# A change to a kernel

A Trainium2 kernel in Tile. Each change is traced through the code before it is run; then its result is given, and at the end why.

## The inputs

From the reference program:

~~~python
D_MODEL = 2048
BATCH = 1
SEQ = 256
DEPTH = 1
GRID_W = 64
CTX_LEN = 256
DA_HEADS = 8
DA_HEAD_DIM = 64
DA_V = 2 * DA_HEAD_DIM
MLA_HEADS = 8
MLA_Q_RANK = 512
MLA_KV_RANK = 256
MLA_NOPE = 128
MLA_ROPE = 64
MLA_V = 128
MLA_SCALE = (MLA_NOPE + MLA_ROPE) ** -0.5
ROPE_DIM = 64
ROPE_THETA = 10000.0
FFN_HIDDEN = -(-8 * D_MODEL // (3 * 256)) * 256
Q_BLOCK = 128
EPS = 1e-6
DA_Q_W = DA_HEADS * 2 * DA_HEAD_DIM
DA_K_W = DA_HEADS * 2 * DA_HEAD_DIM
DA_V_W = DA_HEADS * DA_V
_IN_SIZES = (DA_Q_W, DA_K_W, DA_V_W, MLA_Q_RANK, MLA_KV_RANK, MLA_ROPE, D_MODEL, D_MODEL)
_IN_SPLITS = tuple(sum(_IN_SIZES[:i + 1]) for i in range(len(_IN_SIZES) - 1))
IN_W = sum(_IN_SIZES)
kernel_name = "hybrid_diffattn_mla_gated_dit_block"
_drawn_inputs = setup_inputs
def setup_inputs(seed: int = 0) -> dict:
    key = jax.random.key(seed)
    ks = jax.random.split(key, 22)
    f32 = jnp.float32
    def w(k, shape, fan_in):
        return jax.random.normal(k, shape, f32) * fan_in ** -0.5
    def gain(k, shape):
        return 1.0 + 0.02 * jax.random.normal(k, shape, f32)
    return {
        "x": jax.random.normal(ks[0], (BATCH, SEQ, D_MODEL), f32),
        "c": jax.random.normal(ks[1], (BATCH, D_MODEL), f32),
        "ctx": jax.random.normal(ks[2], (BATCH, CTX_LEN, D_MODEL), f32),
        "c_ctx": jax.random.normal(ks[3], (D_MODEL,), f32),
        "w_ada": w(ks[4], (DEPTH, D_MODEL, 6 * D_MODEL), D_MODEL),
        "b_ada": 0.01 * jax.random.normal(ks[5], (DEPTH, 6 * D_MODEL), f32),
        "norm1_g": gain(ks[6], (DEPTH, D_MODEL)),
        "norm2_g": gain(ks[7], (DEPTH, D_MODEL)),
        "w_in": w(ks[8], (DEPTH, D_MODEL, IN_W), D_MODEL),
        "da_lambda": 0.1 * jax.random.normal(ks[9], (DEPTH, 4, DA_HEAD_DIM), f32),
        "da_subln_g": gain(ks[10], (DEPTH, DA_V)),
        "mla_q_norm_g": gain(ks[11], (DEPTH, MLA_Q_RANK)),
        "mla_kv_norm_g": gain(ks[12], (DEPTH, MLA_KV_RANK)),
        "w_uq": w(ks[13], (DEPTH, MLA_Q_RANK, MLA_HEADS * (MLA_NOPE + MLA_ROPE)), MLA_Q_RANK),
        "w_ukv": w(ks[14], (DEPTH, MLA_KV_RANK, MLA_HEADS * (MLA_NOPE + MLA_V)), MLA_KV_RANK),
        "w_o_da": w(ks[15], (DEPTH, DA_HEADS * DA_V, D_MODEL), DA_HEADS * DA_V),
        "w_o_mla": w(ks[16], (DEPTH, MLA_HEADS * MLA_V, D_MODEL), MLA_HEADS * MLA_V),
        "w_out": w(ks[17], (DEPTH, D_MODEL, D_MODEL), D_MODEL),
        "w_ffn_gate": w(ks[18], (DEPTH, D_MODEL, FFN_HIDDEN), D_MODEL),
        "w_ffn_up": w(ks[19], (DEPTH, D_MODEL, FFN_HIDDEN), D_MODEL),
        "w_ffn_down": w(ks[20], (DEPTH, FFN_HIDDEN, D_MODEL), FFN_HIDDEN),
        "final_norm_g": gain(ks[21], (D_MODEL,)),
    }
def setup_inputs(seed=0):
    import zlib
    import numpy as np
    out = dict(_drawn_inputs(seed))
    spreads = {}
    factors = {'b_ada': 3.789,
     'norm1_g': 8.0,
     'norm2_g': 3.873,
     'da_lambda': 8.0,
     'da_subln_g': 24.118,
     'mla_q_norm_g': 8.0,
     'mla_kv_norm_g': 8.0,
     'final_norm_g': 7.496}
    for name, (base, spread) in spreads.items():
        noise = np.random.default_rng([zlib.crc32(name.encode()), seed]).standard_normal(out[name].shape)
        drawn = base * np.exp(spread * noise) if base else spread * noise
        out[name] = __import__('jax').numpy.asarray(drawn.astype(out[name].dtype))
    for name, factor in factors.items():
        out[name] = (out[name] * factor).astype(out[name].dtype)
    return out
~~~

## The kernel

This version passes the check below.

~~~python
import math
from contextlib import ExitStack
from itertools import chain
import numpy as np
import concourse.bass as bass
import concourse.tile as tile
from concourse import mybir
from concourse._compat import with_exitstack
F32 = mybir.dt.float32
F32R = mybir.dt.float32r
AF = mybir.ActivationFunctionType
ALU = mybir.AluOpType
AX = mybir.AxisListType
PSUM = bass.MemoryType.PSUM
P = 128
D = 2048
KT = D // P
NTOK = 256
NH = 8
FFN = 5632
FT = FFN // P
EPS = 1e-6
LAM_INIT = 0.8 - 0.6 * math.exp(-0.0)
MLA_SCALE = 192 ** -0.5
DA_SCALE = 64 ** -0.5
ORDER = "k0 k1 q0 q1 a0 a1 k2 q2 a2 a3 k3 q3 a4 a5 a6 a7"
NCONST = 256 + 256
def _consts():
    nf = 16
    inv = (np.float32(10000.0) ** (-np.arange(nf, dtype=np.float32) / np.float32(nf))).astype(np.float32)
    t = np.arange(NTOK)
    row = (t // 64).astype(np.float32)
    col = (t % 64).astype(np.float32)
    out = np.zeros((P, NCONST), np.float32)
    for p in range(P):
        d = p % 64
        ang = (row if d < 32 else col) * inv[d % 16]
        out[p, :256] = np.cos(ang)
        out[p, 256:512] = np.sin(ang) * (-1.0 if d % 32 < 16 else 1.0)
    return out
def _tokens_last(inputs):
    return np.ascontiguousarray(np.concatenate([inputs["x"][0].T, inputs["ctx"][0].T], axis=1))
def _columns(inputs):
    out = np.zeros((P, 352), np.float32)
    at = 0
    for v in (inputs["c"], inputs["c_ctx"], inputs["norm1_g"], inputs["norm2_g"], inputs["mla_kv_norm_g"],
              inputs["mla_q_norm_g"], inputs["da_subln_g"]):
        v = v.reshape(-1, P).T
        out[:, at : at + v.shape[1]] = v
        at += v.shape[1]
    out[:, 128:224] = inputs["b_ada"].reshape(-1, P).T
    out[:, 224:352] = np.eye(P, dtype=np.float32)
    return out
@with_exitstack
def kernel_body(
    ctx: ExitStack,
    tc: tile.TileContext,
    xt, vecs, w_ada, b_ada, w_in, da_lambda, w_uq, w_ukv, w_o_da, w_o_mla, w_out, w_gate, w_up, w_down,
    final_g, consts, out,
):
    nc = tc.nc
    w_ada, w_in, w_uq, w_ukv = w_ada[0], w_in[0], w_uq[0], w_ukv[0]
    w_o_da, w_o_mla, w_out = w_o_da[0], w_o_mla[0], w_out[0]
    w_gate, w_up, w_down = w_gate[0], w_up[0], w_down[0]
    out = out[0]
    def pool(name, bufs=1, space=None, side=None):
        st = ExitStack()
        kw = {}
        if space is not None:
            kw["space"] = space
        if side is not None:
            kw["side"] = side
        pl = st.enter_context(tc.tile_pool(name=name, bufs=bufs, reuse_waits="tile", **kw))
        return pl, st.close
    const, _c0 = pool("const")
    ctx.callback(_c0)
    stream, _c1 = pool("stream")
    ctx.callback(_c1)
    pacc, _c2 = pool("pacc", space=PSUM)
    ctx.callback(_c2)
    def acc(name):
        return pacc.tile([P, 512], F32, tag="acc", name=name, bufs=4)
    def ps_s(name):
        return pacc.tile([P, 512], F32, tag="s", name=name, bufs=2)
    def ps_x(name):
        return pacc.tile([P, 512], F32, tag="x", name=name, bufs=2)
    uid = [0]
    def nm(s):
        uid[0] += 1
        return f"{s}{uid[0]}"
    class Acc:
        def __init__(self, t):
            self.t = t
            self.lead = None
        def mm(self, region, lhsT, rhs, last=False):
            key = id(region)
            if self.lead is None:
                self.lead = key
                nc.tensor.matmul(region, lhsT, rhs, start=True, stop=last)
            else:
                nc.tensor.matmul(region, lhsT, rhs, start=False, stop=last, skip_group_check=key != self.lead)
    def load_w(src, a, n):
        raw = stream.tile([P, 1024], F32, tag="raw", name=nm("raw"), bufs=5)
        v = raw[:, : a * n].rearrange("p (a n) -> p a n", a=a)
        nc.sync.dma_start(out=v, in_=src)
        return v
    def split_w(v, a, n):
        wh = stream.tile([P, 1024], F32R, tag="wh", name=nm("wh"), bufs=3)
        wl = stream.tile([P, 1024], F32R, tag="wl", name=nm("wl"), bufs=3)
        h = wh[:, : a * n].rearrange("p (a n) -> p a n", a=a)
        l = wl[:, : a * n].rearrange("p (a n) -> p a n", a=a)
        nc.scalar.copy(h, v)
        nc.vector.tensor_sub(l, v, h.bitcast(F32))
        return h, l
    def wunit(w, k0, a, c0, n):
        src = w[k0 * P : (k0 + a) * P, c0 : c0 + n].rearrange("(a p) n -> p a n", p=P)
        return split_w(load_w(src, a, n), a, n)
    def group_t(w, c0, n, nkt, acts, name, ups=2, tick=None, stagger=1):
        mt = n // P
        nb = len(acts)
        per = 2 // nb
        banks = [Acc(acc(nm(name))) for _ in range(max(1, mt // per))]
        regs = {}
        for m in range(mt):
            for b in range(nb):
                o = ((m % per) * nb + b) * 256
                regs[m, b] = banks[m // per].t[:, o : o + 256]
        nu = nkt // ups
        def part(u, h, l, ms):
            for k in range(ups):
                for m in ms:
                    for b, (ah, al) in enumerate(acts):
                        banks[m // per].mm(regs[m, b], h[:, k, m * P : (m + 1) * P], ah(u * ups + k))
                        banks[m // per].mm(regs[m, b], h[:, k, m * P : (m + 1) * P], al(u * ups + k))
            for k in range(ups):
                for m in reversed(ms):
                    for b, (ah, al) in reversed(list(enumerate(acts))):
                        banks[m // per].mm(regs[m, b], l[:, k, m * P : (m + 1) * P], ah(u * ups + k),
                                           last=u == nu - 1 and k == ups - 1)
        held = []
        for u in range(nu):
            h, l = wunit(w, u * ups, ups, c0, n)
            if u < nu - stagger:
                part(u, h, l, list(range(mt)))
            else:
                held.append((u, h, l))
            if tick is not None:
                tick()
        for m in range(0, mt, per):
            for u, h, l in held:
                part(u, h, l, list(range(m, min(m + per, mt))))
        return [b.t for b in banks]
    def group_b(w, c0, n, nkt, toks, name, ups=2, tick=None, stagger=0):
        nt = len(toks)
        per = 512 // n
        banks = [Acc(acc(nm(name))) for _ in range(nt // per)]
        regs = [banks[t // per].t[:, (t % per) * n : (t % per) * n + n] for t in range(nt)]
        nu = nkt // ups
        def part(u, h, l, order):
            for k in range(ups):
                kt = u * ups + k
                for t in order:
                    ah, al = toks[t]
                    banks[t // per].mm(regs[t], ah(kt), h[:, k, :])
                    banks[t // per].mm(regs[t], al(kt), h[:, k, :])
            for k in range(ups):
                kt = u * ups + k
                for t in reversed(order):
                    banks[t // per].mm(regs[t], toks[t][0](kt), l[:, k, :],
                                       last=u == nu - 1 and k == ups - 1)
        held = []
        for u in range(nu):
            h, l = wunit(w, u * ups, ups, c0, n)
            if u < nu - stagger:
                part(u, h, l, list(range(nt)))
            else:
                held.append((u, h, l))
            if tick is not None:
                tick()
        for t in range(nt):
            for u, h, l in held:
                part(u, h, l, [t])
        return [b.t for b in banks]
    cols = const.tile([P, 352], F32, name="cols")
    nc.scalar.dma_start(out=cols, in_=vecs)
    cst = const.tile([P, NCONST], F32, name="cst")
    cosT, sinT = cst[:, :256], cst[:, 256:512]
    ident = cols[:, 224:352]
    ones = const.tile([P, P], F32, name="ones")
    nc.vector.memset(ones, 1.0)
    mhalf = const.tile([P, 1], F32, name="mhalf")
    nc.vector.memset(mhalf, -0.5)
    epsc = const.tile([P, 1], F32, name="epsc")
    nc.vector.memset(epsc, EPS)
    silu = nc.scalar.activation(cols[:, :32], cols[:, :32], AF.Silu)
    n1g, n2g = cols[:, 32:48], cols[:, 48:64]
    kvg, qg, subg = cols[:, 64:66], cols[:, 66:70], cols[:, 70:71]
    bcol = cols[:, 128:224]
    nc.vector.tensor_scalar_mul(subg, subg, 1.0 - LAM_INIT)
    b1 = const.tile([P, 16], F32, name="b1")
    nc.vector.tensor_scalar_add(b1, bcol[:, 16:32], 1.0)
    ls = const.tile([P, 4], F32, name="ls")
    setup = stream.tile([P, 1024], F32, tag="wl", name="setup", bufs=3)
    lamb, lj = setup[:, 0:256], setup[:, 512:576]
    nc.scalar.dma_start(
        out=lamb, in_=da_lambda.rearrange("a f d -> (a f d)").partition_broadcast(P))
    for i in range(2):
        nc.vector.tensor_tensor_reduce(
            lj, lamb[:, i * 128 : i * 128 + 64], lamb[:, i * 128 + 64 : i * 128 + 128],
            op0=ALU.mult, op1=ALU.add, scale=1.0, scalar=0.0, accum_out=ls[:, i : i + 1])
    with tc.issue_after(silu.ins):
        nc.scalar.preload_act_table_set("natural_log_exp_and_others")
    nc.scalar.activation(ls[:, 0:2], ls[:, 0:2], AF.Exp)
    nlam = ls[:, 2:3]
    nc.vector.tensor_sub(nlam, ls[:, 1:2], ls[:, 0:1])
    nc.vector.tensor_scalar_add(nlam, nlam, -LAM_INIT)
    right, close_right = pool("right", side="right")
    hl = [right.tile([P, KT, 256], F32R, name=f"hl{i}") for i in range(2)]
    hcp, close_hc = pool("hcp", side="right")
    hc = [hcp.tile([P, KT, 256], F32R, name=f"hc{i}") for i in range(2)]
    xp, close_x = pool("xp", side="right")
    xnT = xp.tile([P, KT, 512], F32, name="xnT")
    c32 = xp.tile([P, KT, 32], F32, name="c32")
    nc.gpsimd.memset(c32, 0.0)
    nc.vector.tensor_copy(c32[:, :, 0:2], cols[:, 0:32].rearrange("p (v k) -> p k v", v=2))
    srp, close_sr = pool("srp", side="right")
    def rstd_col(dst, ssq, n):
        nc.vector.tensor_scalar(dst, ssq, 1.0 / n, EPS, op0=ALU.mult, op1=ALU.add)
        nc.gpsimd.tensor_tensor(dst, dst, mhalf, op=ALU.pow)
    kvp, close_kv = pool("kvp")
    ckvn = [kvp.tile([P, 2, 512], F32R, name=f"ckvn{i}") for i in range(2)]
    krn = [kvp.tile([P, 512], F32R, name=f"krn{i}") for i in range(2)]
    def newton(y, q, ps, n):
        nc.scalar.activation(y, ps, AF.Ln, bias=epsc, scale=1.0 / n)
        nc.scalar.activation(y, y, AF.Exp, scale=-0.5)
        nc.scalar.activation(q, y, AF.Square)
        nc.vector.scalar_tensor_tensor(q, ps, n * EPS, q, op0=ALU.add, op1=ALU.mult)
        nc.vector.tensor_scalar(q, q, -0.5 / n, 1.5, op0=ALU.mult, op1=ALU.add)
        nc.vector.tensor_mul(y, y, q)
    xsum = xp.tile([P, 1024], F32, name="xsum")
    for u in range(8):
        rs = slice(u * 2 * P, (u + 1) * 2 * P)
        xu = xnT[:, 2 * u : 2 * u + 2, :]
        nc.sync.dma_start(out=xu, in_=xt[rs, :].rearrange("(a p) n -> p a n", p=P))
        xu = xu.rearrange("p a n -> p (a n)")
        if u == 0:
            nc.scalar.activation(xsum, xu, AF.Square)
        else:
            sq = stream.tile([P, 1024], F32, tag="wh", name=nm("sq"), bufs=3)
            nc.scalar.activation(sq, xu, AF.Square)
            nc.vector.tensor_add(xsum, xsum, sq)
    ps = acc(nm("ps"))
    for i in range(2):
        nc.tensor.matmul(ps, ones, xsum[:, i * 512 : (i + 1) * 512], start=i == 0, stop=i == 1)
    rb = xsum[:, :512]
    newton(rb, xsum[:, 512:], ps, D)
    pgb = ps_x("pgb")
    g0 = [Acc(acc(nm("g0_"))) for _ in range(4)] + [Acc(ps_s(nm("g0_"))) for _ in range(2)] + [Acc(ps_x("g0_x"))]
    g0r = [(b.t[:, :256], b.t[:, 256:]) for b in g0]
    modc = xp.tile([P, KT, 2, 2], F32, name="modc")
    modr = xp.tile([P, 2, 2, 2], F32, name="modr")
    queue, last_load = [], [None]
    def pop(n):
        for f in queue[:n]:
            f()
        del queue[:n]
    bg = [iter(())]
    def tick():
        next(bg[0], None)
    def every(n):
        calls = [0]
        def f():
            calls[0] += 1
            if calls[0] % n == 0:
                tick()
        return f
    def drain():
        for _ in bg[0]:
            pass
    def mod_gemv(fb):
        for kt in (2 * fb, 2 * fb + 1):
            nc.vector.tensor_mul(xnT[:, kt, :], xnT[:, kt, :], rb)
        vs = {}
        for u in range(8):
            if fb == 0 and u >= 5:
                raw = stream.tile([P, 1024], F32, tag="raw", name=nm("raw"), bufs=5)
            else:
                raw = srp.tile([P, 1024], F32, tag="sraw", name=nm("sraw"), bufs=9)
            v = raw.rearrange("p (a s n) -> p a s n", a=2, s=2)
            for s in range(2):
                last_load[0] = nc.sync.dma_start(
                    out=v[:, :, s, :],
                    in_=w_ada[u * 2 * P : (u * 2 + 2) * P, s * D + fb * 256 : s * D + fb * 256 + 256]
                    .rearrange("(a p) n -> p a n", p=P))
            for a in range(2):
                vs[u * 2 + a] = v[:, a, :, :]
            if u % 2:
                for kt in range(u * 2 - 2, u * 2 + 2):
                    j = kt % 4
                    nc.tensor.matmul(pgb[32 * j : 32 * j + 32, :], c32[:, kt, :], vs[kt],
                                     start=kt < 4, stop=kt >= 12, tile_position=(0, 32 * j))
                if u == 1:
                    pop(max(0, len(queue) - 84))
                elif u < 7:
                    pop(22)
                else:
                    pop(10)
        res = xp.tile([P, 512], F32, tag="res", name=nm("res"), bufs=1)
        nc.scalar.copy(res, pgb)
        for j in range(4):
            nc.tensor.transpose(pgb[:, j * P : (j + 1) * P], res[:, j * P : (j + 1) * P], ident)
        pop(10)
        nc.vector.tensor_reduce(
            modr, pgb.rearrange("p (s i g v) -> p s i v g", s=2, i=2, g=4)[:, :, :, 0:2, :], axis=AX.X, op=ALU.add)
        for i in range(2):
            kt = fb * 2 + i
            nc.vector.tensor_scalar(modc[:, kt, 0, :], modr[:, 0, i, :], bcol[:, kt : kt + 1], None, op0=ALU.add)
            nc.vector.tensor_scalar(modc[:, kt, 1, :], modr[:, 1, i, :], b1[:, kt : kt + 1],
                                    n1g[:, kt : kt + 1], op0=ALU.add, op1=ALU.mult)
            for v, hh in enumerate((hl, hc)):
                sh, sc = modc[:, kt, 0, v : v + 1], modc[:, kt, 1, v : v + 1]
                xv = xnT[:, kt, v * 256 : v * 256 + 256]
                nc.scalar.activation(hh[0][:, kt, :], xv, AF.Identity, bias=sh, scale=sc)
                nc.vector.tensor_scalar(xv, xv, sc, sh, op0=ALU.mult, op1=ALU.add)
                nc.vector.tensor_sub(hh[1][:, kt, :], xv, hh[0][:, kt, :].bitcast(F32))
        queue.extend(first_group(fb))
    def first_group(fb):
        k0 = fb * 2
        rs = slice(k0 * P, (k0 + 2) * P)
        v = load_w(w_in[rs, 3584:3904].rearrange("(a p) n -> p a n", p=P), 2, 320)
        wh = stream.tile([P, 1024], F32R, tag="wh", name=nm("wh"), bufs=3)
        wl = stream.tile([P, 1024], F32R, tag="wl", name=nm("wl"), bufs=3)
        h1 = wh[:, :768].rearrange("p (a n) -> p a n", a=2)
        l1 = wl[:, :768].rearrange("p (a n) -> p a n", a=2)
        nc.scalar.copy(h1[:, :, :320], v)
        nc.vector.tensor_sub(l1[:, :, :320], v, h1[:, :, :320].bitcast(F32))
        nc.scalar.copy(h1[:, :, 320:], h1[:, :, 256:320].bitcast(F32))
        nc.scalar.copy(l1[:, :, 320:], l1[:, :, 256:320].bitcast(F32))
        h2, l2 = split_w(load_w(w_in[rs, 1024:1536].rearrange("(a p) n -> p a n", p=P), 2, 512), 2, 512)
        def cut(i, n):
            return (h1, l1)[i][:, :, n * P : (n + 1) * P] if n < 3 else (h2, l2)[i][:, :, (n - 3) * P : (n - 2) * P]
        wide = {0: 3, 1: 4, 2: 0, 3: 1, 4: 5, 5: 2, 6: 6}
        todo = []
        def put(bank, reg, l, r, last=False):
            todo.append(lambda: g0[bank].mm(reg, l, r, last=last))
        def one(m, a):
            kt = k0 + a
            end = kt == KT - 1
            w = cut(0, wide[m])[:, a, :]
            for b, hh in enumerate((hl, hc)):
                put(m, g0r[m][b], w, hh[0][:, kt, :])
                put(m, g0r[m][b], w, hh[1][:, kt, :])
            for b, hh in reversed(list(enumerate((hl, hc)))):
                put(m, g0r[m][b], cut(1, wide[m])[:, a, :], hh[0][:, kt, :], end)
        if fb < 7:
            for ms in ((2, 3, 5), (0, 1, 4, 6)):
                for a in range(2):
                    for m in ms:
                        one(m, a)
        else:
            for m in (0, 1, 5, 2, 3, 4, 6):
                for a in range(2):
                    one(m, a)
        return todo
    with tc.manual_schedule(engines={mybir.EngineType.PE}):
        for fb in range(8):
            mod_gemv(fb)
        pop(len(queue))
    with tc.issue_after(last_load[0].ins):
        nc.sync.dma_start(out=cst, in_=consts)
    close_sr()
    close_x()
    gcol = const.tile([P, 3, KT], F32, name="gcol")
    def gemv(chunk, sink):
        for hf in range(2):
            a = const.tile([P, 1024], F32, tag="gacc", name=nm("gacc"), bufs=1)
            c0 = chunk * D + hf * 1024
            for kt in range(KT):
                raw = stream.tile([P, 1024], F32, tag="raw", name=nm("raw"), bufs=5)
                nc.sync.dma_start(out=raw, in_=w_ada[kt * P : (kt + 1) * P, c0 : c0 + 1024])
                if kt == 0:
                    nc.vector.tensor_scalar_mul(a, raw, cols[:, kt : kt + 1])
                else:
                    nc.vector.scalar_tensor_tensor(a, raw, cols[:, kt : kt + 1], a, op0=ALU.mult, op1=ALU.add)
                if kt < KT - 1:
                    yield
            yield from sink(hf, a)
    def to_cols(dst, chunk):
        def sink(hf, a):
            ps = ps_x(nm("gs"))
            for j in range(4):
                nc.tensor.matmul(ps[32 * j : 32 * j + 32, :256], ones[:, :32], a[:, j * 256 : (j + 1) * 256],
                                 start=True, stop=True, tile_position=(0, 32 * j))
            nc.scalar.copy(a[:, :256], ps[:, :256])
            yield
            for b in range(2):
                nc.tensor.transpose(ps[:, 256 + b * P : 256 + (b + 1) * P], a[:, b * P : (b + 1) * P], ident)
            cs = slice(chunk * KT + hf * 8, chunk * KT + hf * 8 + 8)
            nc.vector.tensor_add(dst[:, hf * 8 : hf * 8 + 8].rearrange("p (j b) -> p j b", j=4),
                                 ps[:, 256:].rearrange("p (b j r) -> p j b r", b=2, j=4)[:, :, :, 0],
                                 bcol[:, cs].rearrange("p (j b) -> p j b", j=4))
            yield
        return sink
    g1c, sh2c, sc2c = gcol[:, 0, :], gcol[:, 1, :], gcol[:, 2, :]
    tp, close_tp = pool("tp")
    def t512(name="t"):
        return tp.tile([P, 512], F32, tag="t", name=nm(name), bufs=5)
    def t256(name="r"):
        return tp.tile([P, 256], F32, tag="r", name=nm(name), bufs=3)
    def col2(name="c"):
        return tp.tile([P, 2], F32, tag="c", name=nm(name), bufs=8)
    shuf = [i ^ 16 for i in range(32)]
    def split(hi, lo, src, scale=None):
        if scale is None:
            nc.scalar.copy(hi, src)
            nc.vector.tensor_sub(lo, src, hi.bitcast(F32))
        else:
            nc.scalar.mul(hi, src, scale)
            nc.vector.scalar_tensor_tensor(lo, src, scale, hi.bitcast(F32), op0=ALU.mult, op1=ALU.subtract)
    def rope_sum(src):
        rot, u = t256(), t256()
        nc.vector.stream_shuffle(rot, src, mask=shuf)
        nc.vector.tensor_mul(u, src, cosT)
        nc.vector.tensor_mul(rot, rot, sinT)
        nc.vector.tensor_add(u, u, rot)
        return u
    def rope(src, hi, lo, scale=None):
        split(hi, lo, rope_sum(src), scale)
    def rstd_rows(ps, n, width):
        mk = t512 if width > 256 else t256
        y, q = mk()[:, :width], mk()[:, :width]
        newton(y, q, ps, n)
        return y
    def act_t(pair):
        return (lambda kt: pair[0][:, kt, :], lambda kt: pair[1][:, kt, :])
    def act_tok(pair, t):
        return (lambda kt: pair[0][:, kt, t * P : (t + 1) * P], lambda kt: pair[1][:, kt, t * P : (t + 1) * P])
    LAT, CTX = act_t(hl), act_t(hc)
    TOKS4 = [act_tok(hl, 0), act_tok(hl, 1), act_tok(hc, 0), act_tok(hc, 1)]
    oTp, close_oT = pool("oT")
    oTa = [oTp.tile([P, NH, 256], F32R, name=f"oTa{i}") for i in range(2)]
    g0s = [b.t for b in g0]
    def evac_latent():
        pq = ps_x(nm("pq"))
        for i in range(2):
            sq = t512()
            nc.scalar.activation(sq, g0s[2 + i], AF.Square)
            nc.tensor.matmul(pq, ones, sq, start=i == 0, stop=i == 1)
        y = rstd_rows(pq, 256, 512)
        for i in range(2):
            t = t512()
            nc.vector.scalar_tensor_tensor(t, g0s[2 + i], kvg[:, i : i + 1], y, op0=ALU.mult, op1=ALU.mult)
            split(ckvn[0][:, i, :], ckvn[1][:, i, :], t)
        rope(g0s[5][:, :256], krn[0][:, :256], krn[1][:, :256])
        split(krn[0][:, 256:], krn[1][:, 256:], g0s[5][:, 256:])
    kp, close_kp = pool("kp")
    HALVES = ((slice(0, 64), slice(64, 128)), (slice(64, 128), slice(0, 64)))
    def evac_dk(ps):
        ks = [kp.tile([P, 512], F32R, tag=f"dk{i}", name=nm("dk"), bufs=4) for i in range(2)]
        u = rope_sum(ps[:, :256])
        for i, (own, other) in enumerate(HALVES):
            split(ks[i][own, 256:], ks[i][other, 256:], ps[own, 256:])
        for i, (own, other) in enumerate(HALVES):
            split(ks[i][own, :256], ks[i][other, :256], u[own, :])
        return ks
    def evac_dq(ps):
        r = []
        for j in range(2):
            qd = [kp.tile([P, 256], F32R, tag=f"dq{i}", name=nm("dq"), bufs=2) for i in range(2)]
            ql = kp.tile([P, 256], F32R, tag="dql", name=nm("dql"), bufs=2)
            u = rope_sum(ps[:, j * 256 : j * 256 + 256])
            for i, (own, other) in enumerate(HALVES):
                split(qd[i][own, :], ql[own, :], u[own, :], DA_SCALE)
                nc.scalar.mul(qd[i][other, :], u[own, :], DA_SCALE)
            r.append((qd, ql))
        return r
    def evac_dv(banks):
        r = []
        for i in range(2):
            vh = kp.tile([P, 4, P], F32R, tag="dvh", name=nm("dvh"), bufs=3)
            vl = kp.tile([P, 4, P], F32R, tag="dvl", name=nm("dvl"), bufs=3)
            for b in range(2):
                src = banks[b].rearrange("p (t n) -> p t n", t=2)[:, :, i * P : (i + 1) * P]
                split(vh[:, 2 * b : 2 * b + 2, :], vl[:, 2 * b : 2 * b + 2, :], src)
            r.append((vh, vl))
        return r
    def smax(ps, e, s):
        m = col2()
        nc.vector.tensor_reduce(m[:, 0:1], ps, axis=AX.X, op=ALU.max, negate=True)
        nc.scalar.activation(e, ps, AF.Exp, bias=m[:, 0:1], scale=1.0, accum_out=s)
    def pt_out(a, ph, pl, qt):
        pt = ps_x(nm("pt"))
        for j in range(4):
            nc.tensor.transpose(pt[:, j * P : (j + 1) * P], a[:, j * P : (j + 1) * P], ident)
        v = pt.rearrange("p (j q) -> p j q", j=4)
        split(ph[:, :, qt * P : (qt + 1) * P], pl[:, :, qt * P : (qt + 1) * P], v)
    def ptile():
        return (tp.tile([P, 4, 256], F32R, tag="ph", name=nm("ph"), bufs=2),
                tp.tile([P, 4, 256], F32R, tag="pl", name=nm("pl"), bufs=2))
    def av(vh, vl, ph, pl):
        po = ps_x(nm("po"))
        o = po[:, :256]
        for j in range(4):
            nc.tensor.matmul(o, vh[:, j, :], ph[:, j, :], start=j == 0, stop=False)
            nc.tensor.matmul(o, vl[:, j, :], ph[:, j, :], start=False, stop=False)
            nc.tensor.matmul(o, vh[:, j, :], pl[:, j, :], start=False, stop=j == 3)
        return po
    def mm3(o, l, r, start, stop):
        nc.tensor.matmul(o, l[0], r[0], start=start, stop=False)
        nc.tensor.matmul(o, l[0], r[1], start=False, stop=False)
        nc.tensor.matmul(o, l[1], r[0], start=False, stop=stop)
    def da_attention(h, q, k, v):
        ph, pl = ptile()
        for qt in range(2):
            e, s = [], col2()
            for i in range(2):
                ps = ps_s(nm("ps"))
                pr = slice(64 * i, 64 * i + 64)
                qs = slice(qt * P, (qt + 1) * P)
                nc.tensor.matmul(ps, q[0][i][:, qs], k[i], start=True, stop=False)
                nc.tensor.matmul(ps, q[1][pr, qs], k[i][pr, :], start=False, stop=True)
                ei = t512()
                smax(ps, ei, s[:, i : i + 1])
                e.append(ei)
            r = col2()
            nc.vector.reciprocal(r, s)
            nc.vector.tensor_mul(r[:, 1:2], r[:, 1:2], nlam)
            nc.scalar.mul(e[0], e[0], r[:, 0:1])
            nc.vector.scalar_tensor_tensor(e[0], e[1], r[:, 1:2], e[0], op0=ALU.mult, op1=ALU.add)
            pt_out(e[0], ph, pl, qt)
        po = av(v[0], v[1], ph, pl)
        sq = t256()
        nc.scalar.activation(sq, po[:, :256], AF.Square)
        nc.tensor.matmul(po[:, 256:], ones, sq, start=True, stop=True)
        y = rstd_rows(po[:, 256:], P, 256)
        nc.vector.scalar_tensor_tensor(y, po[:, :256], subg, y, op0=ALU.mult, op1=ALU.mult)
        split(oTa[0][:, h, :], oTa[1][:, h, :], y)
    bg[0] = chain(gemv(2, to_cols(g1c, 2)), gemv(4, to_cols(sc2c, 4)), gemv(3, to_cols(sh2c, 3)))
    for p in range(4):
        if p == 0:
            dk = [evac_dk(g0s[i]) for i in (0, 1)]
            evac_latent()
            dk += [evac_dk(g0s[i]) for i in (4, 6)]
        elif p == 1:
            dk = dk[2:]
        else:
            dk = [evac_dk(b) for b in group_t(w_in, 1024 + p * 256, 256, KT, [LAT, CTX], "dk", ups=4, tick=tick)]
        dq = evac_dq(group_t(w_in, p * 256, 256, KT, [LAT], "dq", ups=4)[0])
        dv = evac_dv(group_b(w_in, 2048 + p * 256, 256, KT, TOKS4, "dv", ups=4, tick=tick))
        for i in range(2):
            da_attention(2 * p + i, dq[i], dk[i], dv[i])
    close_kp()
    close_hc()
    oTbp, close_oTb = pool("oTbp")
    oTb = [oTbp.tile([P, NH, 256], F32R, name=f"oTb{i}") for i in range(2)]
    qp, close_qp = pool("qp")
    cq = group_t(w_in, 3072, 512, KT, [LAT], "cq", tick=None)
    cqn = [qp.tile([P, 4, 256], F32R, name=f"cqn{i}") for i in range(2)]
    pq = ps_x(nm("pq"))
    for i in range(2):
        sq = t512()
        nc.scalar.activation(sq, cq[i], AF.Square)
        for j in range(2):
            nc.tensor.matmul(pq[:, :256], ones, sq[:, j * 256 : j * 256 + 256], start=i + j == 0, stop=i + j == 2)
    y = rstd_rows(pq[:, :256], 512, 256)
    for i in range(4):
        t = t256()
        nc.vector.scalar_tensor_tensor(t, cq[i // 2][:, (i % 2) * 256 : (i % 2) * 256 + 256], qg[:, i : i + 1], y,
                                       op0=ALU.mult, op1=ALU.mult)
        split(cqn[0][:, i, :], cqn[1][:, i, :], t)
    kvs, qs_ = {}, {}
    def mla_kv(p):
        h, l = wunit(w_ukv, 0, 2, p * 512, 512)
        kn = []
        for i in range(2):
            b = acc(nm("kn"))
            for kt in range(2):
                cs = slice(i * 256, i * 256 + P)
                mm3(b, (h[:, kt, cs], l[:, kt, cs]), (ckvn[0][:, kt, :], ckvn[1][:, kt, :]), kt == 0, kt == 1)
            t = [qp.tile([P, 512], F32R, tag=f"kn{j}", name=nm("kn"), bufs=4) for j in range(2)]
            split(t[0], t[1], b)
            kn.append(t)
        vb = [Acc(acc(nm("mv"))), Acc(acc(nm("mv")))]
        hv = h.rearrange("p a (h n) -> p a h n", h=2)[:, :, :, 128:256]
        lv = l.rearrange("p a (h n) -> p a h n", h=2)[:, :, :, 128:256]
        vregs = [vb[t // 2].t[:, (t % 2) * 256 : (t % 2) * 256 + 256] for t in range(4)]
        for kt in range(2):
            for t in range(4):
                ts_ = slice(t * P, (t + 1) * P)
                vb[t // 2].mm(vregs[t], ckvn[0][:, kt, ts_], hv[:, kt])
                vb[t // 2].mm(vregs[t], ckvn[1][:, kt, ts_], hv[:, kt])
            for t in reversed(range(4)):
                ts_ = slice(t * P, (t + 1) * P)
                vb[t // 2].mm(vregs[t], ckvn[0][:, kt, ts_], lv[:, kt], last=kt == 1)
        mv = []
        for i in range(2):
            t = [qp.tile([P, 4, P], F32R, tag=f"mv{j}", name=nm("mv"), bufs=4) for j in range(2)]
            for b in range(2):
                src = vb[b].t.rearrange("p (t n) -> p t n", t=2)[:, :, i * P : (i + 1) * P]
                split(t[0][:, 2 * b : 2 * b + 2, :], t[1][:, 2 * b : 2 * b + 2, :], src)
            mv.append(t)
        kvs[p] = kn, mv
    def mla_q(p):
        qb = [Acc(acc(nm("qn"))), Acc(acc(nm("qr")))]
        regs = [qb[0].t[:, :256], qb[0].t[:, 256:], qb[1].t[:, :256]]
        for u in range(2):
            v = load_w(w_uq[u * 256 : (u + 1) * 256, p * 384 : (p + 1) * 384].rearrange("(a p) n -> p a n", p=P), 2, 384)
            wh = stream.tile([P, 1024], F32R, tag="wh", name=nm("wh"), bufs=3)
            wl = stream.tile([P, 1024], F32R, tag="wl", name=nm("wl"), bufs=3)
            vv = v.rearrange("p a (h n) -> p a h n", h=2)
            hv = wh[:, :768].rearrange("p (a n) -> p a n", a=2)
            lv = wl[:, :768].rearrange("p (a n) -> p a n", a=2)
            for n0, n1, o0 in ((0, 128, 0), (128, 192, 256)):
                w_ = n1 - n0
                dst = hv[:, :, o0 : o0 + 2 * w_].rearrange("p a (h n) -> p a h n", h=2)
                dl = lv[:, :, o0 : o0 + 2 * w_].rearrange("p a (h n) -> p a h n", h=2)
                nc.scalar.copy(dst, vv[:, :, :, n0:n1])
                nc.vector.tensor_sub(dl, vv[:, :, :, n0:n1], dst.bitcast(F32))
            for a in range(2):
                kt = u * 2 + a
                for m in (0, 1, 2):
                    b = qb[m // 2]
                    cs = slice(m * P, (m + 1) * P)
                    b.mm(regs[m], hv[:, a, cs], cqn[0][:, kt, :])
                    b.mm(regs[m], hv[:, a, cs], cqn[1][:, kt, :])
                for m in (2, 1, 0):
                    b = qb[m // 2]
                    cs = slice(m * P, (m + 1) * P)
                    b.mm(regs[m], lv[:, a, cs], cqn[0][:, kt, :], last=kt == 3)
        qn = []
        for i in range(2):
            t = [qp.tile([P, 256], F32R, tag=f"qn{j}", name=nm("qn"), bufs=2) for j in range(2)]
            split(t[0], t[1], regs[i], MLA_SCALE)
            qn.append(t)
        qr = [qp.tile([P, 256], F32R, tag=f"qr{j}", name=nm("qr"), bufs=2) for j in range(2)]
        u = rope_sum(regs[2])
        for i in range(2):
            own, other = slice(64 * i, 64 * i + 64), slice(64 - 64 * i, 128 - 64 * i)
            split(qr[i][own, :], qr[i][other, :], u[own, :], MLA_SCALE)
        qs_[p] = qn, qr
    def mla_attention(h):
        qn, qr = qs_[h // 2]
        kn, mv = kvs[h // 2]
        qn, kn, mv = qn[h % 2], kn[h % 2], mv[h % 2]
        ph, pl = ptile()
        pr = slice(64 * (h % 2), 64 * (h % 2) + 64)
        for qt in range(2):
            qs = slice(qt * P, (qt + 1) * P)
            ps = ps_s(nm("ps"))
            mm3(ps, (qn[0][:, qs], qn[1][:, qs]), (kn[0], kn[1]), True, False)
            nc.tensor.matmul(ps, qr[h % 2][:, qs], krn[0], start=False, stop=False)
            nc.tensor.matmul(ps, qr[h % 2][pr, qs], krn[1][pr, :], start=False, stop=True)
            e, s = t512(), col2()
            smax(ps, e, s[:, 0:1])
            nc.vector.reciprocal(s[:, 1:2], s[:, 0:1])
            nc.scalar.mul(e, e, s[:, 1:2])
            pt_out(e, ph, pl, qt)
        po = av(mv[0], mv[1], ph, pl)
        split(oTb[0][:, h, :], oTb[1][:, h, :], po[:, :256])
    for step in ORDER.split():
        (mla_kv if step[0] == "k" else mla_q if step[0] == "q" else mla_attention)(int(step[1:]))
    close_qp()
    mtp, close_mt = pool("mtp", side="right")
    mT = [mtp.tile([P, KT, 256], F32R, name=f"mT{i}") for i in range(2)]
    yp, close_yp = pool("yp")
    for g in range(4):
        c0 = g * 512
        sg = []
        for name, base in (("ga", 3904), ("gb", 5952)):
            bk = group_t(w_in, base + c0, 512, KT, [LAT], name, tick=every(2))
            t = yp.tile([P, 2, 512], F32, tag=name, name=nm(name), bufs=1)
            for i in range(2):
                nc.scalar.activation(t[:, i, :], bk[i], AF.Sigmoid)
            sg.append(t)
        for i, (w, ot) in enumerate(((w_o_da, oTa), (w_o_mla, oTb))):
            bk = group_t(w, c0, 512, 8, [act_t(ot)], "yab", tick=tick)
            for j in range(2):
                nc.vector.tensor_mul(sg[i][:, j, :], sg[i][:, j, :], bk[j])
        for j in range(2):
            nc.vector.tensor_add(sg[0][:, j, :], sg[0][:, j, :], sg[1][:, j, :])
            d = slice(g * 4 + j * 2, g * 4 + j * 2 + 2)
            split(mT[0][:, d, :].rearrange("p a n -> p (a n)"), mT[1][:, d, :].rearrange("p a n -> p (a n)"),
                  sg[0][:, j, :])
    close_yp()
    close_oTb()
    close_oT()
    close_tp()
    close_kv()
    tc.keep_in_program_order(nc.scalar.preload_act_table_set("natural_log_exp_and_others"))
    xtp, close_xt = pool("xtp")
    x2k = xtp.tile([P, 2, D], F32, name="x2k")
    h2p, close_h2 = pool("h2p")
    h2 = [h2p.tile([P, KT, 256], F32R, name=f"h2{i}") for i in range(2)]
    op, close_op = pool("op")
    x2T = op.tile([P, KT, 256], F32, name="x2T")
    gs2 = const.tile([P, KT], F32, name="gs2")
    sqa = op.tile([P, 512], F32, name="sqa")
    nc.gpsimd.memset(sqa, 0.0)
    pq = ps_x(nm("pq"))
    for g in range(4):
        nc.sync.dma_start(out=x2T[:, g * 4 : (g + 1) * 4, :],
                          in_=xt[g * 512 : (g + 1) * 512, :256].rearrange("(a p) n -> p a n", p=P))
        bk = group_t(w_out, g * 512, 512, KT, [act_t(mT)], "wo", tick=every(2), stagger=1)
        for j in range(2):
            for a in range(2):
                kt = g * 4 + j * 2 + a
                nc.vector.scalar_tensor_tensor(x2T[:, kt, :], bk[j][:, a * 256 : a * 256 + 256], g1c[:, kt : kt + 1],
                                               x2T[:, kt, :], op0=ALU.mult, op1=ALU.add)
            sq = op.tile([P, 512], F32, tag="sq", name=nm("sq"), bufs=2)
            k0 = g * 4 + j * 2
            nc.scalar.activation(sq, x2T[:, k0 : k0 + 2, :].rearrange("p a n -> p (a n)"), AF.Square)
            if g < 3:
                nc.vector.tensor_add(sqa, sqa, sq)
            else:
                if j == 0:
                    nc.tensor.matmul(pq[:, :256], ones, sqa[:, :256], start=True, stop=False)
                    nc.tensor.matmul(pq[:, :256], ones, sqa[:, 256:], start=False, stop=False)
                nc.tensor.matmul(pq[:, :256], ones, sq[:, :256], start=False, stop=False)
                nc.tensor.matmul(pq[:, :256], ones, sq[:, 256:], start=False, stop=j == 1)
    drain()
    nc.vector.scalar_tensor_tensor(gs2, sc2c, 1.0, n2g, op0=ALU.add, op1=ALU.mult)
    tp, close_tp = pool("tp3")
    y = rstd_rows(pq[:, :256], D, 256)
    for kt in range(KT):
        t = op.tile([P, 256], F32, tag="ht", name=nm("ht"), bufs=3)
        nc.vector.scalar_tensor_tensor(t, x2T[:, kt, :], gs2[:, kt : kt + 1], y, op0=ALU.mult, op1=ALU.mult)
        nc.scalar.activation(h2[0][:, kt, :], t, AF.Identity, bias=sh2c[:, kt : kt + 1])
        nc.vector.scalar_tensor_tensor(h2[1][:, kt, :], t, sh2c[:, kt : kt + 1], h2[0][:, kt, :].bitcast(F32),
                                       op0=ALU.add, op1=ALU.subtract)
    for g in range(4):
        for t in range(2):
            pt = ps_s(nm("pt"))
            for j in range(4):
                nc.tensor.transpose(pt[:, j * P : (j + 1) * P], x2T[:, g * 4 + j, t * P : (t + 1) * P], ident)
            nc.scalar.copy(x2k[:, t, g * 512 : (g + 1) * 512], pt)
    close_tp()
    close_op()
    close_mt()
    close_right()
    hp, close_hp = pool("hp", side="right")
    hid = [hp.tile([P, FT, 256], F32R, name=f"hid{i}") for i in range(2)]
    g2b = hp.tile([P, D], F32, name="g2b")
    nc.scalar.dma_start(out=g2b, in_=b_ada[0, 5 * D :].partition_broadcast(P))
    gp, close_gp = pool("gp")
    ones_r = hp.tile([P, P], F32R, name="ones_r")
    nc.scalar.copy(ones_r, ones)
    def keep(hf, a):
        h, l = split_w(a.rearrange("p (a n) -> p a n", a=2), 2, 512)
        for i in range(2):
            ps = ps_x(nm("gs"))
            nc.tensor.matmul(ps, ones_r, h[:, i, :], start=True, stop=False)
            nc.tensor.matmul(ps, ones_r, l[:, i, :], start=False, stop=True)
            gs = g2b[:, hf * 1024 + i * 512 : hf * 1024 + (i + 1) * 512]
            nc.vector.tensor_add(gs, gs, ps)
        yield
    bg[0] = gemv(5, keep)
    for g in range(11):
        c0 = g * 512
        bk = group_t(w_gate, c0, 512, KT, [act_t(h2)], "gate", tick=tick if g >= 2 else None)
        s = gp.tile([P, 2, 512], F32, tag="s", name=nm("s"), bufs=1)
        for j in range(2):
            nc.scalar.activation(s[:, j, :], bk[j], AF.Silu)
        bk = group_t(w_up, c0, 512, KT, [act_t(h2)], "up")
        for j in range(2):
            nc.vector.tensor_mul(s[:, j, :], s[:, j, :], bk[j])
            d = slice(g * 4 + j * 2, g * 4 + j * 2 + 2)
            split(hid[0][:, d, :].rearrange("p a n -> p (a n)"), hid[1][:, d, :].rearrange("p a n -> p (a n)"),
                  s[:, j, :])
    drain()
    HT = [act_tok(hid, 0), act_tok(hid, 1)]
    close_gp()
    close_h2()
    ssq = [const.tile([P, 5], F32, name=f"ssq{i}") for i in range(2)]
    dp, close_dp = pool("dp")
    fgb = dp.tile([P, D], F32, name="fgb")
    nc.scalar.dma_start(out=fgb, in_=final_g.partition_broadcast(P))
    for b in range(4):
        banks = group_b(w_down, b * 512, 512, FT, HT, "down", stagger=3 if b == 3 else 0)
        for t in range(2):
            u = dp.tile([P, 512], F32, tag="u", name=nm("u"), bufs=2)
            sq = dp.tile([P, 512], F32, tag="sq", name=nm("sq"), bufs=2)
            w = 512 if b < 3 else 256
            for j in range(512 // w):
                js, cs = slice(j * w, (j + 1) * w), slice(b * 512 + j * w, b * 512 + (j + 1) * w)
                nc.vector.tensor_mul(u[:, js], banks[t][:, js], g2b[:, cs])
                done = nc.vector.tensor_add(x2k[:, t, cs], x2k[:, t, cs], u[:, js])
                nc.scalar.activation(sq[:, js], x2k[:, t, cs], AF.Square, accum_out=ssq[t][:, b + j : b + j + 1])
            if b < 3:
                cs = slice(b * 512, (b + 1) * 512)
                nc.gpsimd.tensor_mul(x2k[:, t, cs], x2k[:, t, cs], fgb[:, cs])
    for t in range(2):
        r = const.tile([P, 1], F32, tag="fr", name=nm("fr"), bufs=2)
        nc.vector.reduce_sum(r, ssq[t], axis=AX.X)
        rstd_col(r, r, D)
        for b in range(4):
            cs = slice(b * 512, (b + 1) * 512)
            o = x2k[:, t, cs]
            if b == 3:
                with tc.issue_after(done.ins):
                    nc.vector.scalar_tensor_tensor(o, o, r, fgb[:, cs], op0=ALU.mult, op1=ALU.mult)
            elif b == 0:
                (nc.vector.tensor_scalar_mul if t else nc.scalar.mul)(o, o, r)
            else:
                nc.scalar.mul(o, o, r)
            (nc.scalar if t and b in (0, 2) else nc.sync).dma_start(out=out[t * P : (t + 1) * P, cs], in_=o)
    close_dp()
    close_hp()
    close_xt()
_INS = ["w_ada", "b_ada", "w_in", "da_lambda", "w_uq", "w_ukv", "w_o_da", "w_o_mla", "w_out",
        "w_ffn_gate", "w_ffn_up", "w_ffn_down", "final_norm_g"]
_OUTS = [((1, 256, 2048), "float32")]
def kernel(**inputs):
    import numpy as _np
    import concourse.bacc as _bacc
    import concourse.tile as _tile
    from concourse import mybir as _mybir
    from concourse.bass_utils import run_bass_kernel_spmd as _run
    nc = _bacc.Bacc("TRN2", target_bir_lowering=False, num_devices=1)
    arrays, args = {}, []
    data = [("xt", _tokens_last(inputs)), ("vecs", _columns(inputs))]
    data += [(n, _np.ascontiguousarray(inputs[n])) for n in _INS] + [("consts", _consts())]
    for name, a in data:
        arrays[f"in_{name}_dram"] = a
        args.append(nc.dram_tensor(f"in_{name}_dram", a.shape, _mybir.dt.from_np(a.dtype), kind="ExternalInput").ap())
    for i, (shape, dtype) in enumerate(_OUTS):
        dt = _mybir.dt.from_np(_np.dtype(dtype))
        args.append(nc.dram_tensor(f"out_{i}_dram", shape, dt, kind="ExternalOutput").ap())
    with _tile.TileContext(nc) as tc:
        kernel_body(tc, *args)
    r = _run(nc, [arrays], core_ids=[0])
    return r.results[0]["out_0_dram"]
~~~

## The check

Each version is built for the chip and then run in the instruction-level simulator with its race detector on. The run must end, and the outputs must be finite and agree with the reference within bounds. A version can fail by a data race, a semaphore race, a deadlock, NaN or inf, wrong values, a read of memory that it has not written, or a refusal by the build. The simulator fills memory that was never written with NaN and refuses most reads of bytes that still belong to an earlier tile. Tile gives a tile its slot at its first write; tiles of one tag take their slots in the order in which the code first writes them, while other ready work may be reordered; a deadlock over slots is found when the kernel is built.

## Change 1, to the kernel above

~~~diff
--- before.py
+++ after.py
@@ -467,11 +467,13 @@
         r = []
         for j in range(2):
             qd = [kp.tile([P, 256], F32R, tag=f"dq{i}", name=nm("dq"), bufs=2) for i in range(2)]
-            ql = kp.tile([P, 256], F32R, tag="dql", name=nm("dql"), bufs=2)
+            ql = [kp.tile([P, 256], F32R, tag=f"dql{i}", name=nm("dql"), bufs=2) for i in range(2)]
             u = rope_sum(ps[:, j * 256 : j * 256 + 256])
             for i, (own, other) in enumerate(HALVES):
-                split(qd[i][own, :], ql[own, :], u[own, :], DA_SCALE)
+                split(qd[i][own, :], ql[i][own, :], u[own, :], DA_SCALE)
                 nc.scalar.mul(qd[i][other, :], u[own, :], DA_SCALE)
+                nc.vector.scalar_tensor_tensor(ql[i][other, :], u[own, :], DA_SCALE, qd[i][own, :].bitcast(F32),
+                                               op0=ALU.mult, op1=ALU.subtract)
             r.append((qd, ql))
         return r
     def evac_dv(banks):
@@ -515,10 +517,9 @@
             e, s = [], col2()
             for i in range(2):
                 ps = ps_s(nm("ps"))
-                pr = slice(64 * i, 64 * i + 64)
                 qs = slice(qt * P, (qt + 1) * P)
                 nc.tensor.matmul(ps, q[0][i][:, qs], k[i], start=True, stop=False)
-                nc.tensor.matmul(ps, q[1][pr, qs], k[i][pr, :], start=False, stop=True)
+                nc.tensor.matmul(ps, q[1][i][:, qs], k[i], start=False, stop=True)
                 ei = t512()
                 smax(ps, ei, s[:, i : i + 1])
                 e.append(ei)
@@ -643,13 +644,12 @@
         kn, mv = kvs[h // 2]
         qn, kn, mv = qn[h % 2], kn[h % 2], mv[h % 2]
         ph, pl = ptile()
-        pr = slice(64 * (h % 2), 64 * (h % 2) + 64)
         for qt in range(2):
             qs = slice(qt * P, (qt + 1) * P)
             ps = ps_s(nm("ps"))
             mm3(ps, (qn[0][:, qs], qn[1][:, qs]), (kn[0], kn[1]), True, False)
             nc.tensor.matmul(ps, qr[h % 2][:, qs], krn[0], start=False, stop=False)
-            nc.tensor.matmul(ps, qr[h % 2][pr, qs], krn[1][pr, :], start=False, stop=True)
+            nc.tensor.matmul(ps, qr[h % 2][:, qs], krn[1], start=False, stop=True)
             e, s = t512(), col2()
             smax(ps, e, s[:, 0:1])
             nc.vector.reciprocal(s[:, 1:2], s[:, 0:1])
~~~

### Trace

1. The diff, in order.
   - `evac_dq`: tag `dql` (`[P, 256]` F32R, bufs=2) becomes tags `dql0` and `dql1`, bufs=2 each, in pool `kp`.
   - The same loop: `split` writes `ql[i][own, :]`, and a new `scalar_tensor_tensor` writes `ql[i][other, :]`.
   - `da_attention`: `pr` goes, and the second score matmul takes `q[1][i][:, qs]` and all of `k[i]`.
   - `mla_attention`: `pr` goes, and the last score matmul takes all of `qr[h % 2]` and `krn[1]`.

2. Do the DA rows pair correctly? For i=0, `own` is 0:64 and `other` is 64:128. `evac_dk` puts k hi in `own` and k lo in `other`. `qd[0]` holds q hi in both halves, so the first matmul gives qh·kh + qh·kl. The old second matmul gave ql·kh over 64 rows. The new `ql[0]` holds q lo in both halves, so the new one gives ql·kh + ql·kl. For i=1 the halves swap in `qd`, `ql` and `k` alike. The sum is the complete product of the split values, so the arithmetic is good.

3. Is the added vector operation legal and ordered? Its inputs are `u[own, :]` and `qd[i][own, :]`, both SBUF and both starting at partition 0 (i=0) or 64 (i=1). Each pair therefore shares a start quadrant, so the hang case for two SBUF inputs in the Trainium skill's VectorE page does not arise. The output starts at the other half, the same move that `split(ks[i][own, :256], ks[i][other, :256], u[own, :])` makes. `qd[i][own, :]` is written by `nc.scalar.mul(hi, src, scale)` inside `split` beforehand, and Tile tracks that dependency. F32R is written as subtraction output and qd is read through the F32 bitcast, as `split` does. The step closes.

4. Is every row of `ql[i]` written before the 128-row matmul? `split` writes 64 rows and the new line the other 64, all 256 columns. Slots: j=0 and j=1 take the two slots of each `dql` tag. At p=1 the j=0 tile needs the slot whose last reader is `da_attention(0, ...)`, already traced. No wait cycle follows from the tags.

5. MLA: `mla_q` puts q hi in `own` and q lo in `other` of `qr[i]`. `krn[0]` carries k hi in both halves because `h1[:, :, 320:]` duplicates columns 256:320. The third-last product gives qh·kh + ql·kh. `krn[1]` is written on all 128 rows, columns :256 by `rope` and 256: by `split`, and holds k lo in both halves. The new matmul gives qh·kl + ql·kl. The values are right, and `stop=True` stays on the last matmul of the group.

6. Does `kp` still fit? It opens while `hcp` is open (`close_hc()` follows `close_kp()`). Bytes per partition, small tiles padded to 32 B:
   - `const`: 1408 + 2048 + 512 + 32 + 32 + 64 + 32 + 192 + 4096 (`gacc`) = 8416; the later `gs2`, `ssq` and `fr` add 64 + 64 + 64, giving 8608.
   - `stream`: 11 × 4096 = 45056.
   - `right` 32768, `hcp` 32768.
   - `kvp`: 8192 + 4096 = 12288.
   - `tp`: t 10240, r 3072, c 256, ph 8192, pl 8192 = 29952.
   - `oT`: 16384.
   - Everything outside `kp`: 177824.
   - `kp` before: dk 16384, dq 4096, dql 2048, dvh 6144, dvl 6144 = 34816. After: 36864.

   The totals are 212640 before and 214688 after.

7. What is the limit? The Trainium skill's SBUF page gives 224 KiB active less 16 KiB of DMA descriptor scratch, about 208 KiB: 229376 − 16384 = 212992. The old total lies 352 B under it and the new one 1696 B over it.

8. Could padding or lifetimes recover 1696 B? Unpadded, `c` costs 64 instead of 256 and the small `const` tiles save 152, leaving 214344. Leaving out the late `const` tiles (112 B unpadded) gives 214232, still 1240 B over. `xp` and `srp` are already closed and not counted. `right`, `hcp`, `kvp`, `tp` and `oT` all hold data read during the DA loop, so none is free.

9. Cross-check of the budget against other phases: the MLA phase is 161440 + `qp` 49152 = 210592; the modulation phase is 119200 + `xp` 41248 + `srp` 36864 + `kvp` 12288 = 209600. Both lie under 212992, which agrees with that limit.

10. The arithmetic, slot order and operand legality close. The one fault is 2048 B of extra `dql` space where 352 B were free. It does not depend on the schedule and is met at allocation, before any simulation. The remaining doubt is the exact size of the reserved scratch. The forecast is that the build finds no space for pool `kp`.

Verdict before the run: the build refuses it (chance of passing: 7 in 100).

### Result

The version was refused by the build.

~~~text
ValueError: Not enough space for pool "kp" with 36 kb per partition, max_allocated=0 in MemoryType.SB. There was 34.1875 kb per partition left
  Pool allocated at kernel.py:73
  line 829, in kernel: kernel_body(tc, *args)
~~~

## Trying a fix

Steps 6 and 10 found it: doubled `dql` makes `kp` 36864 B, the message's 36 kb, against 34.1875 kb (35008 B) left. The shortfall is 1856 B. Dropping one 2048 B buffer of tag `t` in `tp` supplies it and keeps both full-height `dql` tiles.

~~~diff
--- before.py
+++ after.py
@@ -405,5 +405,5 @@
     tp, close_tp = pool("tp")
     def t512(name="t"):
-        return tp.tile([P, 512], F32, tag="t", name=nm(name), bufs=5)
+        return tp.tile([P, 512], F32, tag="t", name=nm(name), bufs=4)
     def t256(name="r"):
         return tp.tile([P, 256], F32, tag="r", name=nm(name), bufs=3)
~~~

The space left for `kp` becomes 35008 + 2048 = 37056 B against 36864 B, so 192 B stay free. The new risk is a slot deadlock on `t`. `evac_latent` needs `y`, `q` and one `t` after its squares are released, and each `qt` of `da_attention` holds two exponent tiles, so four slots suffice. No value changes, and the phases after `kp` only gain room. The widened matmuls, not yet simulated, read fully written rows. Chance of passing: 91 in 100.

The patched version passed the check.

The patch cures the fault for the check: `kp` was placed and the full-height matmuls ran with correct values. It gives up one slot of tag `t`, but no part of the change. `evac_latent` does not need "`y`, `q` and one `t`" together: `q` is last read before `t` is written. Nor do all later phases "gain room", since those after `close_tp()` have no tag `t`. The patched version was not run on a chip.

## Why change 1 failed

The deciding rule comes from the message: a pool must fit in the bytes per partition that the pools open at that moment leave. `hl`, `hc`, `ckvn`, `krn`, `tp`, `oTa`, `const` and `stream` are all held there; `close_hc()`, for one, comes only after `close_kp()`. Before the change the one `dql` tag kept `kp` at 34816 B, which fitted with 192 B to spare.

On a chip. The build refuses this version, so no program exists and nothing reaches a chip.

The trace in hindsight. The forecast before the run was right. Step 6 decided it with the growth of `kp` from 34816 to 36864 B, set against the limit in step 7.

Step 5 is false: "The third-last product gives qh·kh + ql·kh"; the `krn[0]` matmul is the second-last of five.

Steps 6 and 7 together are 160 B off: with the limit of 212992 the message implies 177984 outside `kp`, not 177824. Either 160 B went uncounted, which makes the totals 212800 and 214848, or the real limit is 160 B lower; the message does not say which. Step 7 is false in "352 B under it" and "1696 B over it": 192 and 1856. Step 10 is false in "352 B were free": 192. Step 8's "1240 B over" carries the same 160 B error.

Step 8 is loose in "all hold data read during the DA loop": `ckvn`, `krn` and `oTa` are written in that loop and, apart from `split` reading back its own hi tile, read only after it, so they must be held for that reason. Nor does "so none is free" hold for every slot of `tp`, since the patched version gives up one slot of tag `t`.

The result shows that the usable space is close to 212992 B, but not the exact size of the scratch. The patched version bears out the values in steps 2 and 5.

To carry over. When a change adds slots or enlarges tiles where SBUF is nearly full, as by splitting one tag into two, add up every pool open at that moment in bytes and compare the added bytes (tile bytes times `bufs` for each tag) with what is left.
